# A change to a kernel

A Trainium2 kernel in raw Bass. Each change is traced through the code before it is run; then its result is given, and at the end why.

## The inputs

From the reference program:

~~~python
D_MODEL = 1024
BATCH = 1
SEQ = 512
DEPTH = 1
MIX_WIDTH = D_MODEL
SSM_WIDTH = MIX_WIDTH // 2
ATTN_WIDTH = MIX_WIDTH - SSM_WIDTH
SSM_GROUP = 16
SSM_GROUPS = SSM_WIDTH // SSM_GROUP
SSM_STATE = 64
HEAD_DIM = 64
N_HEADS = ATTN_WIDTH // HEAD_DIM
IDX_HEADS = 8
IDX_DIM = 64
TOPK_MAX = 256
QBLOCK = 32
NUM_BUCKETS = 32
MAX_DISTANCE = 128
EPS = 1e-6
DT_MIN = 1e-3
DT_MAX = 1e-1
SPLITS = (SSM_WIDTH, SSM_WIDTH, ATTN_WIDTH, ATTN_WIDTH, ATTN_WIDTH, ATTN_WIDTH,
          IDX_HEADS * IDX_DIM, IDX_DIM, IDX_HEADS)
IN_WIDTH = 2 * SSM_WIDTH + 4 * ATTN_WIDTH + IDX_HEADS * IDX_DIM + IDX_DIM + IDX_HEADS
RET_HEADS = 4
RET_DK = 128
RET_DV = 256
RET_CHUNK = 128
GLA_HEADS = 4
GLA_DK = 128
GLA_DV = 256
GLA_RANK = 16
GLA_TAU = 16.0
GLA_LOG_GATE_MIN = -1.0
GLA_CHUNK = 64
SWA_Q_HEADS = 16
SWA_KV_HEADS = 4
SWA_HEAD_DIM = 64
SWA_WINDOW = 128
N_BRANCH = 3
BRANCH_WIDTH = RET_HEADS * RET_DV
D_FF = -(-8 * D_MODEL // (3 * 256)) * 256
NORM_EPS = 1e-6
GN_EPS = 1e-5
def setup_inputs(seed=0):
    out = dict(first_inputs(seed))
    for name, value in second_inputs(seed + 1).items():
        if name != "x":
            out[name + "_2"] = value
    return out
def setup_inputs(seed=0):
    import zlib
    import numpy as np
    out = dict(_drawn_inputs(seed))
    spreads = {}
    factors = {'rel_bias': 2.826,
     'norm_g': 4.743,
     'b_ada': 7.967,
     'q_gain': 8.0,
     'k_gain': 8.0,
     'a_re': 64.0,
     'a_im': 64.0,
     'log_dt': 64.0,
     'b_re': 64.0,
     'b_im': 64.0,
     'c_re': 64.0,
     'c_im': 64.0,
     'b_glu': 64.0,
     'ret_norm_b_2': 18.232,
     'attn_sinks_2': 51.139,
     'norm_mix_post_2': 4.848,
     'ret_norm_w_2': 7.289,
     'gla_w_alpha2_2': 3.169,
     'gla_b_alpha_2': 8.0,
     'gla_norm_w_2': 6.835,
     'norm_ffn_pre_2': 3.573,
     'norm_ffn_post_2': 4.953}
    for name, (base, spread) in spreads.items():
        noise = np.random.default_rng([zlib.crc32(name.encode()), seed]).standard_normal(out[name].shape)
        drawn = base * np.exp(spread * noise) if base else spread * noise
        out[name] = __import__('jax').numpy.asarray(drawn.astype(out[name].dtype))
    for name, factor in factors.items():
        out[name] = (out[name] * factor).astype(out[name].dtype)
    return out
~~~

## The kernel

This version passes the check below. Parts that the changes do not touch are left out, as marked.

~~~python
from contextlib import ExitStack
import numpy as np
import concourse.bass as bass
from concourse import mybir
P = 128
SEQ = 512
D = 1024
KT = D // P
TT = SEQ // P
WC = 256
EPS_RMS = 1e-6
EPS_GN = 1e-5
GROUPS, GCH, NSTATE = 32, 16, 64
PAIRS = GROUPS // 2
STEPS = 8
CHUNKS = SEQ // STEPS
HEADS = 8
TOPK = 128
BUCKET_STARTS = [0, 1, 2, 3, 4, 5, 6, 7, 8, 9, 10, 11, 12, 13, 14, 15, 16, 19, 21, 24, 27, 31, 35,
                 40, 46, 52, 59, 67, 77, 87, 99, 113]
BIAS_LEN = 640
D_FF = 2816
FT = D_FF // P
NEG_MASKED, NEG_TAKEN, NEG_BETWEEN, NEG_LOGIT = -2e38, -3e38, -2.5e38, -1e30
GLA_CHUNK = 64
TURN = 6.283185
ROUNDER = 12582912.0
VEC_SIZES = [("c", 8), ("norm_g", 8), ("b_ada", 24), ("q_gain", 1), ("k_gain", 1), ("b_glu", 4),
             ("norm_mix_pre", 8), ("norm_mix_post", 8), ("ret_w", 8), ("ret_b", 8), ("gla_b", 4),
             ("gla_w", 8), ("norm_ffn_pre", 8), ("norm_ffn_post", 8), ("sinks", 16)]
VEC = {}
_at = 0
for _name, _n in VEC_SIZES:
    VEC[_name] = (_at, _at + _n)
    _at += _n
VECS = _at
def _cols(name, c0, n, kt=KT, row0=0):
    return [(name, row0, kt, [(c0 + i * WC, WC)]) for i in range(n // WC)]
KV2 = 7184
def swa_heads(m):
    return 8 * (m // 4) + m % 4, 8 * (m // 4) + 4 + m % 4
STAGES = [
    ("ada_shift_scale", [t for i in range(4) for c in (0, 1024) for t in _cols("w_ada", c + i * WC, WC)]),
# ... lines 44 to 61 left out
    ("merge2", [t for p in range(4) for t in _cols("w_in2", 9744 + p * WC, WC)
                + _cols("w_branch2", p * WC, WC)]),
# ... lines 64 to 68 left out
    ("merge0", [t for p in range(4) for t in _cols("w_in2", 7696 + p * WC, WC)
                + _cols("w_branch0", p * WC, WC)]),
    ("gla_g", _cols("w_in2", 5120, 1024)),
    ("merge1", [t for p in range(4) for t in _cols("w_in2", 8720 + p * WC, WC)
                + _cols("w_branch1", p * WC, WC)]),
    ("out2", _cols("w_out2", 0, 1024)),
    ("ffn_up", [t for p in range(D_FF // WC) for t in _cols("w_gate", p * WC, WC)
                + _cols("w_up", p * WC, WC)]),
    ("ffn_down", [("w_down", k * D, min(KT, FT - k * KT), [(c * WC, WC)])
# ... lines 78 to 82 left out
RAW_SLOTS = 3
# ... lines 84 to 98 left out
class Group:
    def __init__(self, index, kts, split0):
        self.g = index
# ... lines 102 to 122 left out
def hybrid_blocks(nc, wstream, xT, vecs, consts, head_rows, onehot, rel_bias, ssm_vec, ssm_b, ssm_c, d_skip,
# ... lines 124 to 126 left out
    G, STREAM = plan()
    SPLIT_TILES = sum(kind == "split" for kind, _, _ in STREAM)
    SPLIT_AT = [i for i, (kind, _, _) in enumerate(STREAM) if kind == "split"]
# ... lines 130 to 134 left out
    with ctx:
# ... lines 136 to 145 left out
        def sem(name):
            return ctx.enter_context(nc.semaphore(name))
# ... lines 148 to 165 left out
        (w_raw,), (w_lo,) = views([("room_w", [P, RAW_SLOTS, KT, WC], f32)],
                                  [("w_raw", [P, RAW_SLOTS, KT, WC], f32)], [("w_lo", [P, RAW_SLOTS, KT, WC], f32r)])
        w_hi = sb("w_hi", [P, 2, KT, WC], f32r)
# ... lines 169 to 179 left out
        (h_hi, h_lo, win_re, win_im, bb_re, bb_im, b_re, b_im, c_re, c_im, sv, pw_re, pw_im, tmp, btab, mrow, grow, silu_g, silu_w,
# ... lines 181 to 184 left out
         gq, gk, gv, kdT, ebl, ga, al2, rst, la, lb, eb, kd, am, st, mo, w_wide, g_hi, g_lo) = placed(
            (H0, "h_hi", [P, KT, SEQ], f32r), (H0 + 16 * K, "h_lo", [P, KT, SEQ], f32r),
            (F0 + 16 * K, "win_re", [P, PAIRS, P], f32), (F0 + 24 * K, "win_im", [P, PAIRS, P], f32),
            *[(F0 + 82 * K + i * K, n, [P, PAIRS, GCH], f32)
              for i, n in enumerate(("bb_re", "bb_im", "b_re", "b_im", "c_re", "c_im"))],
# ... lines 190 to 197 left out
            *[(X0 + 4 * K * i, n, [P, PAIRS, CHUNKS], f32) for i, n in enumerate(("xa", "xb", "ga_", "gb_"))],
# ... lines 199 to 215 left out
            (F0 + 68 * K, "svd", [P, TT, WC], f32), (F0 + 72 * K, "lg", [P, 2, 4, 256], f32),
# ... lines 217 to 223 left out
            *[(F0 + (64 + 2 * i) * K, n, [GCH if n in ("ga", "al2") else P, SEQ], f32)
              for i, n in enumerate(("ga", "al2", "rst", "la", "lb", "eb", "kd"))],
            (F0 + 95 * K, "am", [P, TT, P], f32), (F0 + 88 * K, "st", [P, 7, 256], f32),
            (F0 + 32 * K, "mo", [P, KT, SEQ], f32), (F0 + 90 * K, "w_wide", [P, KT, WC], f32r),
# ... lines 228 to 231 left out
        raw_loaded = [sem(f"raw_loaded{i}") for i in range(RAW_SLOTS)]
        raw_used = sem("raw_used")
        w_high = sem("w_high")
        w_low = sem("w_low")
# ... lines 236 to 247 left out
        ki_copied, ki_doubled, wi_ready, wi_row, wi_psum, mod_row, gate_row = sem("ki_copied"), sem("ki_doubled"), sem("wi_ready"), sem("wi_row"), sem("wi_psum"), sem("mod_row"), sem("gate_row")
        az_ready, tanh_ready, tanh_used = sem("az_ready"), sem("tanh_ready"), sem("tanh_used")
        x_act, kr_psum, k_ready, heads_loaded = sem("x_act"), sem("kr_psum"), sem("k_ready"), sem("heads_loaded")
        silu_zero, c_ready, ada_done, mod_ready = sem("silu_zero"), sem("c_ready"), sem("ada_done"), sem("mod_ready")
        setup_trig, trig_ready = sem("setup_trig"), sem("trig_ready")
        turns_ready, rotation_ready = sem("turns_ready"), sem("rotation_ready")
        win_ready, wint_psum, wint_act, wint_dve = sem("win_ready"), sem("wint_psum"), sem("wint_act"), sem("wint_dve")
        cl_ready, strip_psum, strip_act, strip_dve = sem("cl_ready"), sem("strip_psum"), sem("strip_act"), sem("strip_dve")
        strip_ready, toep_zero, toep_loaded = sem("strip_ready"), sem("toep_zero"), sem("toep_loaded")
        bias_psum, bias_copied, bias_stored, bias_loaded = sem("bias_psum"), sem("bias_copied"), sem("bias_stored"), sem("bias_loaded")
        u_act, u_stored, ut_loaded = sem("u_act"), sem("u_stored"), sem("ut_loaded")
        x_psum, state_ready, y_psum, y_act, y_dve = sem("x_psum"), sem("state_ready"), sem("y_psum"), sem("y_act"), sem("y_dve")
        zt_psum, z_ready, sig_ready, sig_used = sem("zt_psum"), sem("z_ready"), sem("sig_ready"), sem("sig_used")
        copied_act, copied_dve = sem("copied_act"), sem("copied_dve")
        rel_psum, relu_ready, rel_used = sem("rel_psum"), sem("relu_ready"), sem("rel_used")
        lg_psum, lg_ready, p_exp, p_norm = sem("lg_psum"), sem("lg_ready"), sem("p_exp"), sem("p_norm")
        lg_read, pt_psum, pt_ready, pv_psum, pv_read = sem("lg_read"), sem("pt_psum"), sem("pt_ready"), sem("pv_psum"), sem("pv_read")
# ... lines 265 to 271 stand in the diff
        gkd_ready, gkdT_psum, gkdT_ready, gla_loaded = sem("gkd_ready"), sem("gkdT_psum"), sem("gkdT_ready"), sem("gla_loaded")
        kv_psum, kv_read = sem("kv_psum"), sem("kv_read")
        merged_ready, mo_ready, x2_ready, dn_ready = sem("merged_ready"), sem("mo_ready"), sem("x2_ready"), sem("dn_ready")
        end_done = sem("end_done")
        y_tile, out_ready, out_stored = sem("y_tile"), sem("out_ready"), sem("out_stored")
        block = ctx.enter_context(nc.Block())
        STATS = ["norm0", "q", "k", "norm1", "post1", "norm2", "post2"]
        sizes = {"norm0": 8, "q": 4, "k": 4, "norm1": 8, "norm2": 8, "post1": 8, "post2": 8}
        PRESUM = ("norm0", "norm1", "post1", "norm2", "post2")
        SQ0, ROOT = {}, {}
        for i, name in enumerate(STATS):
            SQ0[name] = sum(sizes[n] for n in STATS[:i])
            ROOT[name] = i
        def v(name, m):
            a, _ = VEC[name]
            return vec[:, a + m:a + m + 1]
# ... lines 288 to 307 left out
        def end_cols(t):
            return slice(t * HALF, t * HALF + HALF)
        def narrow(x):
            return x.rearrange("p k c -> p (k c)")[:, 0:KT * N_IDX].rearrange("p (k c) -> p k c", c=N_IDX)
        def w_low_of(sl):
            return w_lo[:, SPLIT_AT[sl] % RAW_SLOTS, :, :]
# ... lines 314 to 333 left out
        REL_BANKS = (5, 6, 7, 3)
        LG_BANKS, PT_BANKS, PV_BANK = (3, 4), (5, 6), 7
        SL_BANKS, ST_BANKS, SV_BANK = (3, 4), (5, 6), 7
        SC_BANKS, O_BANKS, KV_BANKS = (3, 4), (5, 6), (3, 4)
        GO_BANKS, GS_BANK, GZ_BANK = (6, 7), 5, 7
        TURN_BANK = 7
        by_token = sqb[:, :, :].rearrange("p a (t c) -> p (a t) c", c=256)
        nroot, nrstd = small[:, 8:8 + TT], small[:, 12:12 + TT]
        bn, mv = small[:, 0:24].rearrange("p (t c) -> p t c", c=6), small[:, 24:32].rearrange("p (t c) -> p t c", c=2)
        hroot, hrstd = small[:, 32:36], small[:, 36:40]
        def kv_tile(n):
            return bank[KV_BANKS[n % 2]][:, n // 2 % 2 * 256:n // 2 % 2 * 256 + 256]
        def swa_at(n):
            return n // 8, n // 2 % TT, n % 2
        def merge_step(j):
            i, half = j // 2, j % 2
# ... lines 350 to 355 stand in the diff
            SIG[name] = n_sig
            n_sig += n
        PT_END = [32 + sum(1 if swa_at(m)[1] == 0 else 2 for m in range(n + 1)) for n in range(16)]
# ... lines 359 to 366 stand in the diff
        RET_FILL = [(gr, half) for name in ("ret_q", "ret_k", "ret_v") for gr in G[name] for half in range(2)]
        MERGE_FILL = {n: [(gr, half) for gr in G[f"merge{n}"] for half in range(2)] for n in (0, 2)}
        @block.sync
        def _(sp):
            for t, src in ((vec[:, :], vecs), (oh[:, :], onehot), (rb[:, :], rel_bias), (dsk[:, :], d_skip)):
                sp.dma_start(t, src).then_inc(in_small, 16)
            sp.dma_start(sv[:, 0:3, :], ssm_vec).then_inc(in_ssm, 16)
            for i in range(4):
                sp.dma_start(xr[:, 2 * i:2 * i + 2, :], xT[:, 2 * i:2 * i + 2, :]).then_inc(in_x[i], 16)
            sp.dma_start(cst[:, :], consts).then_inc(in_cst, 16)
            for i, (kind, n, (_, _, kt, _)) in enumerate(STREAM):
                if i == 3:
                    for t, src in ((b_re[:, :, :], ssm_b[0]), (b_im[:, :, :], ssm_b[1])):
                        sp.dma_start(t, src).then_inc(in_b, 16)
                if i == 10:
                    for t, src in ((c_re[:, :, :], ssm_c[0]), (c_im[:, :, :], ssm_c[1])):
# ... lines 383 to 386 left out
                if i >= RAW_SLOTS:
                    was, k, _ = STREAM[i - RAW_SLOTS]
# ... lines 389 to 392 left out
                if i == 8:
                    sp.dma_start(narrow(w_raw[:, i % RAW_SLOTS]),
                                 wstream[i][:, 0:KT * N_IDX].rearrange("p (t c) -> p t c", c=N_IDX)
                                 ).then_inc(raw_loaded[i % RAW_SLOTS], 16)
                    continue
                sp.dma_start(w_raw[:, i % RAW_SLOTS, 0:kt, :],
                             wstream[i][:, 0:kt * WC].rearrange("p (t c) -> p t c", c=WC)
                             ).then_inc(raw_loaded[i % RAW_SLOTS], 16)
# ... lines 401 to 407 left out
        def _(pool):
# ... lines 409 to 423 left out
                pool.dma_start(bass.AP(u_dram, (STEPS - 1 - step) * GCH * GROUPS * CHUNKS,
                                       [[CHUNKS, P // GCH], [GROUPS * CHUNKS, GCH], [P // GCH * CHUNKS, 4], [1, CHUNKS]]),
                               uf[:, :, step, :]).then_inc(u_stored, 16)
            pool.wait_ge(u_stored, 16 * STEPS)
            pool.dma_start(ut[:, :, :].rearrange("p g k -> p (g k)"), u_dram.ap()).then_inc(ut_loaded, 16)
            pool.wait_ge(rel_used, 32)
            pool.dma_start(sgb[0:HEADS, 0, :], head_rows).then_inc(heads_loaded, 16)
            pool.wait_ge(strip_ready, 1)
            pool.wait_ge(toep_zero, 1)
            for s in range(STEPS):
                r = (STEPS - 1 - s) * GCH
                pool.dma_start(toep[r:r + GCH, :, s * GCH:P],
                               strip[:, :, 0:P - s * GCH]).then_inc(toep_loaded, 16)
            pool.wait_ge(state_ready, 1)
            pool.memset(silu_g[:, :, :], 0.0).then_inc(silu_zero, 1)
            pool.wait_ge(y_psum, 4)
# ... lines 440 to 445 stand in the diff
            pool.dma_start(x1_dram, xr[:, :, :].rearrange("p t n -> p (t n)")).then_inc(x1_stored, 16)
            pool.wait_ge(act_low, AT["y0"] + 8)
            pool.dma_start(rst[:, :], reset).then_inc(gla_loaded, 16)
            pool.dma_start(al2[:, :], alpha2).then_inc(gla_loaded, 16)
            pool.wait_ge(x1_stored, 16)
            pool.wait_ge(act_low, AT["merged"] + 8)
            pool.dma_start(xr[:, :, :].rearrange("p t n -> p (t n)"), x1_dram).then_inc(x1_back, 16)
            pool.wait_ge(x1_back, 16)
        @block.tensor
        def _(pe):
            def mm(out, lhsT, rhs, start, stop):
                return pe.matmul(out, lhsT, rhs, start=start, stop=stop)
            def gemm_half(gr, half, kind, hi, lo, k0=0, permuted=False, need=None, count=1, counts=None,
                          ready=act_low, fill=None, quarters=None):
                kt, s = gr.kts[0], gr.s
                bk = pbanks(gr)[half]
                if uses(gr, half):
                    pe.wait_ge(bank_free[bk], uses(gr, half))
                if quarters is None:
                    pe.wait_ge(w_low, s + 1)
                wh, wl = hi_of(s), w_low_of(s)
                if kind == "fm":
                    c = slice(half * P, half * P + P)
# ... lines 469 to 478 left out
                else:
                    for t in (2 * half, 2 * half + 1):
                        out = bank[bk][:, (t % 2) * WC:(t % 2) * WC + WC]
                        for k in range(kt):
                            a = k0 + k
                            if need is not None and t == 0:
                                pe.wait_ge(act_low, need + k + 1)
                            if permuted:
                                ah, al = (x[:, a, t:SEQ:4] for x in (hi, lo))
                            else:
                                ah, al = (x[:, a, t * P:t * P + P] for x in (hi, lo))
                            mm(out, ah, wh[:, k, :], k == 0, False)
                            mm(out, ah, wl[:, k, :], False, False)
                            ins = mm(out, al, wh[:, k, :], False, k == kt - 1)
                            if fill is not None and k % 4 == 3 and (t % 2 == 0 or k < 4):
                                fill(2 * (t % 2) + k // 4)
                ins.then_inc(group_done, count)
            def gemm_unit(gr, half, k, hi, lo):
                s = gr.s
                bk = pbanks(gr)[half]
# ... lines 499 to 504 stand in the diff
                mm(out, wh[:, k, c], hi[:, k, :], k == 0, False)
                mm(out, wh[:, k, c], lo[:, k, :], False, False)
                ins = mm(out, wl[:, k, c], hi[:, k, :], False, k == KT - 1)
                if k == KT - 1:
                    ins.then_inc(group_done, 1)
            def gemm(gr, kind, hi, lo, k0=0, permuted=False, need=None, between=None, counts=None):
                gemm_half(gr, 0, kind, hi, lo, k0, permuted, need, counts=counts)
                if between is not None:
                    between()
                gemm_half(gr, 1, kind, hi, lo, k0, permuted, need)
            def gemm_long(gr, hi, lo, need):
                b = pbanks(gr)
                for half in range(2):
                    pe.wait_ge(bank_free[b[half]], uses(gr, half))
                n_tiles, k_all, k_at = len(gr.kts), sum(gr.kts), 0
                for j, kt in enumerate(gr.kts):
                    s = gr.s + j
                    pe.wait_ge(w_low, s + 1)
                    wh, wl = hi_of(s), w_low_of(s)
                    for half in range(2):
                        c = slice(half * P, half * P + P)
# ... lines 526 to 541 left out
            def ada_groups(name, i, lhs, out):
                tile, raw = G[name][i]
                pe.wait_ge(raw_loaded[tile % RAW_SLOTS], 16 * (tile // RAW_SLOTS + 1))
                for k in range(KT):
                    rows = slice(k % 4 * 32, k % 4 * 32 + 32)
                    ins = mm(out[rows, :], lhs[:, k, :], w_raw[:, tile % RAW_SLOTS, k, :], k < 4, k >= 4)
# ... lines 548 to 566 left out
            def presummed(name):
                pe.wait_ge(root_ready, ROOT[name])
                pe.wait_ge(presum_ready, PRESUM.index(name) + 1)
# ... lines 570 to 594 left out
            for i in range(8):
                ada_groups("ada_shift_scale", i, silu_w, bank[4 + i // 2][:, i % 2 * WC:i % 2 * WC + WC])
# ... lines 597 to 614 left out
            pe.wait_ge(w_low, gr.s + 1)
            wh, wl = narrow(w_hi[:, gr.s % 2]), narrow(w_low_of(gr.s))
# ... lines 617 to 631 left out
            def input_turns(part):
                if part == 0:
                    pe.wait_ge(win_ready, 1)
                src = (win_re, win_im)[part]
                for b in range(4):
                    if part:
# ... lines 638 to 644 left out
            def relevance(i0, i1):
                for i in range(i0, i1):
                    qt, h = i // 8, i % 8
                    hp = slice((h % 2) * 64, (h % 2) * 64 + 64)
# ... lines 649 to 679 left out
            for w, gr in enumerate(G["q"]):
# ... lines 681 to 703 left out
            def output_strips():
                for i in range(4):
                    for part in range(2):
                        bb, cl = ((bb_re, cl_re), (bb_im, cl_im))[part]
                        for q in range(4):
                            for r in range(2):
                                rows = slice(64 * r, 64 * r + 64)
                                out = bank[5 + r][32 * q:32 * q + GCH, i * P:i * P + P]
                                ins = mm(out, bb[rows, 4 * q + i, :], cl[rows, 4 * q + i, 0:P], part == 0, part == 1)
# ... lines 713 to 736 left out
            for i in range(2):
                ada_groups("ada_gate", i, silu_g, bank[3][:, i * WC:i * WC + WC])
            pe.wait_ge(state_ready, 1)
            pe.wait_ge(toep_loaded, 16 * STEPS)
            for q in range(4):
                pe.wait_ge(k_ready, q + 1)
                for i in range(4):
                    j = 4 * q + i
                    outs = [bank[4 + q][64 * r:64 * r + 64, i * P:i * P + P] for r in range(2)]
                    for g, cl in ((ga_, cl_re), (gb_, cl_im)):
                        for r in range(2):
                            rows = slice(64 * r, 64 * r + 64)
# ... lines 749 to 753 left out
            ada_groups("ada_gate", 2, silu_g, bank[3][:, 0:WC])
# ... lines 755 to 763 left out
            ada_groups("ada_gate", 3, silu_g, bank[3][:, WC:2 * WC])
# ... lines 765 to 770 left out
            def logits(j):
# ... lines 772 to 774 left out
                for r in range(2):
                    rows = slice(64 * r, 64 * r + 64)
# ... lines 777 to 795 left out
                    for r in range(2):
                        c = (2 * p + r) * 64
                        ins = mm(bank[PV_BANK][64 * r:64 * r + 64, p * P:p * P + P], v32[:, s, c:c + 64],
                                 pT[:, r, s, :], s == 0, s == qt)
                        if s == qt:
                            ins.then_inc(pv_psum, 1)
            logits(0)
            gemm_half(*GATE_HALVES[0], "fm", h_hi, h_lo)
            unit = 0
            for j in range(16):
                if j + 1 < 16:
                    logits(j + 1)
                transposes(j)
                if j:
                    values(j - 1)
                for _ in range(GATE_UNITS[j]):
# ... lines 812 to 817 stand in the diff
            pe.wait_ge(pv_read, 4)
            gemm_half(G["swa_k"][0], 0, "fm", g_hi, g_lo, need=0, ready=gain_low)
            last_stats("norm1")
            gemm_half(G["swa_k"][0], 1, "fm", g_hi, g_lo)
            gemm(G["swa_q"][0], "fm", g_hi, g_lo)
            for w in range(1, 4):
                gemm(G["swa_q"][w], "fm", h_hi, h_lo, need=AT["norm1"] if w == 1 else None)
            gemm(G["swa_v"][0], "tm", h_hi, h_lo)
            pe.wait_ge(copied_act, 5)
            pe.wait_ge(copied_dve, 5)
            def swa_logits(n):
                p, qb, hf = swa_at(n)
                if n:
                    pe.wait_ge(lg_read, 32 + 4 * n)
                k0 = max(qb - 1, 0) * P
                w = (qb + 1) * P - k0
                for i in range(2):
                    for r in range(2):
                        rows = slice(64 * r, 64 * r + 64)
# ... lines 837 to 919 left out
            for w, gr in enumerate(G["ret_g"]):
# ... lines 921 to 935 left out
            for h, gr in enumerate(G["gla_v"]):
# ... lines 937 to 945 left out
            def chunk_states(h, n0, n1):
                for n in range(n0, n1):
                    pr = slice((n % 2) * 64, (n % 2) * 64 + 64)
# ... lines 949 to 957 left out
            for h in range(4):
# ... lines 959 to 969 left out
                for e in range(2):
# ... lines 971 to 973 left out
                    for n in range(max(4 * e, 1), 4 * e + 4):
                        rows = slice(n % 2 * 64, n % 2 * 64 + 64)
# ... lines 976 to 989 left out
            for i, gr in enumerate(G["merge1"]):
# ... lines 991 to 994 left out
            for w, gr in enumerate(G["out2"]):
# ... lines 996 to 1002 left out
            wide = [(gr, half, hi_of(gr.s), w_low_of(gr.s)) for gr, half in
                    ((G["ffn_up"][0], 0), (G["ffn_up"][0], 1), (G["ffn_up"][1], 0))]
            pe.wait_ge(w_low, G["ffn_up"][1].s + 1)
# ... lines 1006 to 1008 left out
            for k in range(KT):
                pe.wait_ge(act_low, AT["norm2"] + k + 1)
                for gr, half, wh, wl in wide:
                    out, c = bank[pbanks(gr)[half]][:, :], slice(half * P, half * P + P)
# ... lines 1013 to 1018 left out
            pe.wait_ge(presum_ready, PRESUM.index("norm2") + 1)
# ... lines 1020 to 1024 left out
            def end_stats(t):
                s0 = SQ0["post2"] + 6 + 2 * t
                pe.wait_ge(root_ready, ROOT["post2"] + t)
                pe.wait_ge(presum_ready, PRESUM.index("post2") + 1)
                if t:
                    pe.wait_ge(out_ready, KT)
                tiles = [(stat_bank("post2")[:, i:i + 1], slice(i * P, i * P + P)) for i in (2 * t, 2 * t + 1)]
                for i, (out, c) in enumerate(tiles):
                    mm(out, rstd[:, c], ones[:, 0:1], i == 0, False)
                for half in range(2):
                    pe.wait_ge(sq_ready, s0 + half + 1)
                    for i, (out, c) in enumerate(tiles):
# ... lines 1037 to 1042 left out
            for t in range(2):
                for half in range(2):
                    pe.wait_ge(bank_free[end_bank(t, half)], end_uses(t, half))
                for j, kt in enumerate(gr.kts):
                    wh, wl = hi_of(gr.s + j), w_low_of(gr.s + j)
                    pe.wait_ge(w_low, gr.s + j + 1)
                    for half in range(2):
                        c = slice(half * P, half * P + P)
# ... lines 1051 to 1064 left out
        def _(act):
# ... lines 1066 to 1071 left out
            def split_high(s):
                if s >= SPLIT_TILES:
                    return
                i = SPLIT_AT[s]
                kt = STREAM[i][2][2]
                act.wait_ge(raw_loaded[i % RAW_SLOTS], 16 * (i // RAW_SLOTS + 1))
                if s >= 2 and s not in WIDE:
                    act.wait_ge(*tile_used(s - 2))
                if s == 0:
                    act.copy(narrow(hi_of(s)), narrow(w_raw[:, i % RAW_SLOTS])).then_inc(w_high, 1)
                    return
                act.copy(hi_of(s)[:, 0:kt, :], w_raw[:, i % RAW_SLOTS, 0:kt, :]).then_inc(w_high, 1)
# ... lines 1084 to 1094 left out
            def root_of(name, n, e=0):
# ... lines 1096 to 1098 left out
                act.activation(root[:, :], stat_bank(name)[:, :], ACT.Sqrt, bias=eps[:, e:e + 1],
                               scale=1.0 / n).then_inc(root_ready, 1)
# ... lines 1101 to 1113 left out
            settle(act.activation(btab[:, 0:320], bank[4][0:HEADS, 0:320], ACT.Copy, scale=-1.0))
            act.activation(btab[:, 320:640], bank[5][0:HEADS, 0:320], ACT.Copy, scale=-1.0).then_inc(bias_copied, 1)
# ... lines 1116 to 1129 left out
            act.activation(nroot, bank[3][:, 0:TT], ACT.Sqrt, bias=eps[:, 0:1], scale=1.0 / D).then_inc(root_ready, 1)
            settle(act.activation(warm[:, :], eps[:, 0:1], ACT.Sin))
            modulation_row(0)
            def half_turn(x, turn):
                settle(act.activation(x, turn, ACT.Sin, scale=-0.5 * TURN))
            def sine(x):
                act.activation(x, x, ACT.Sin, scale=-TURN)
            def cosine(x):
                settle(act.activation(x, x, ACT.Square, scale=2.0 ** 0.5))
                return act.activation(x, x, ACT.Identity, scale=-1.0, bias=ones[:, 0:1])
# ... lines 1140 to 1150 left out
            def evacuate(gr, half, dst, scale=1.0):
                bk = pbanks(gr)[half]
                act.wait_ge(group_done, 2 * gr.g + half + 1)
                act.activation(dst, bank[bk][:, :], ACT.Copy, scale=scale).then_inc(bank_free[bk], 1)
                act.wait_ge(bank_free[bk], freed(gr, half))
            def evacuate_tm(gr, half, dst):
                bk = pbanks(gr)[half]
                act.wait_ge(group_done, 2 * gr.g + half + 1)
                act.copy(dst, bank[bk][:, :].rearrange("p (t c) -> p t c", c=WC)).then_inc(bank_free[bk], 1)
# ... lines 1160 to 1165 left out
            act.activation(sqb[64:64 + HEADS, 0, :], bank[bk[0]][64:64 + HEADS, :], ACT.Copy,
                           scale=float(HEADS) ** -0.5).then_inc(wi_row, 1)
# ... lines 1168 to 1171 left out
            for w, gr in enumerate(G["q_idx"]):
# ... lines 1173 to 1176 left out
            def input_turned(part):
                dst = (win_re, win_im)[part]
                for b in range(4):
                    act.wait_ge(wint_psum, 4 * part + b + 1)
                    act.copy(dst[:, 4 * b:4 * b + 4, :],
                             bank[4 + b][:, :].rearrange("p (i c) -> p i c", c=P)).then_inc(wint_act, 1)
            for w, gr in enumerate(G["ssm_u"]):
# ... lines 1184 to 1223 left out
            act.activation(toep[:, :, :], ones[:, 0:1, None].to_broadcast([P, GROUPS, P]), ACT.Copy, scale=0.0)\
# ... lines 1225 to 1227 left out
            act.activation(stat[:, 4, :], bank[4][:, 0:32], ACT.Sqrt, bias=eps[:, 0:1],
                           scale=1.0 / 64).then_inc(root_ready, 1)
# ... lines 1230 to 1232 left out
            for half in range(2):
                for i, (dst, bk) in enumerate(((ga_, 4 + half), (gb_, 6 + half))):
# ... lines 1235 to 1251 left out
            act.activation(stat[:, 0, :], bank[3][:, 0:32], ACT.Sqrt, bias=eps[:, 0:1],
                           scale=1.0 / 64).then_inc(root_ready, 1)
            for w, gr in enumerate(G["v"]):
                if w == 0:
                    evacuate_tm(gr, 0, v32[:, 0:2, 0:WC])
                    evacuate_tm(gr, 1, v32[:, 2:4, 0:WC])
# ... lines 1258 to 1260 left out
                for half in range(2):
# ... lines 1262 to 1264 left out
                    evacuate_tm(gr, half, v32[:, 2 * half:2 * half + 2, w * WC:(w + 1) * WC])
# ... lines 1266 to 1291 left out
            for w, gr in enumerate(G["glu"]):
# ... lines 1293 to 1302 left out
            def probabilities(i):
                qt = i // 8
                act.wait_ge(lg_ready, i + 1)
                act.activation(prob(i, qt), prob(i, qt), ACT.Exp, scale=-1.0,
                               bias=stat[:, 1, i:i + 1], accum_out=stat[:, 2, i:i + 1]).then_inc(p_exp, 1)
            def turned_copy(i):
                qt, r = i // 8, i % 2
                act.wait_ge(pt_psum, i + 1)
                if i >= 2:
                    act.wait_ge(pv_psum, i - 1)
                act.copy(pT[:, r, 0:qt + 1, :],
                         bank[PT_BANKS[r]][:, 0:P * (qt + 1)].rearrange("p (s c) -> p s c", c=P))\
                   .then_inc(pt_ready, 1)
            def gate_high(n, part):
                s = GATE_TILES[n].s
                i = SPLIT_AT[s]
                if part == 0:
                    act.wait_ge(raw_loaded[i % RAW_SLOTS], 16 * (i // RAW_SLOTS + 1))
                    act.wait_ge(*tile_used(s - 2))
                ks = slice(4 * part, 4 * part + 4)
# ... lines 1323 to 1328 stand in the diff
                act.wait_ge(group_done, 2 * gr.g + half + 1)
                settle(act.copy((az, sz)[n // 4][:, n % 4, :], bank[bk][:, :]))
                act.nop().then_inc(bank_free[bk], 1)
            def gate_silu(x, ms):
                for m in ms:
                    ins = act.activation(x[:, m, :], x[:, m, :], ACT.Silu)
                ins.then_inc(az_ready, 1)
            def gate_tanh(m):
                if m >= 2:
                    act.wait_ge(tanh_used, m - 1)
                act.activation((root, rstd)[m % 2][:, :], az[:, m, :], ACT.Tanh, scale=0.5).then_inc(tanh_ready, 1)
            def attn_kept(qt):
                act.wait_ge(pv_psum, 8 * qt + 8)
                act.copy(q32[:, :, qt * P:qt * P + P],
                         bank[PV_BANK][:, :].rearrange("p (c q) -> p c q", q=P)).then_inc(pv_read, 1)
            def attn_high(qt):
# ... lines 1345 to 1353 left out
            ahead(GATE_TILES[0])
# ... lines 1355 to 1382 left out
            for w, gr in enumerate(G["out1"]):
                ahead(gr)
                for m in (2 * w, 2 * w + 1):
                    act.wait_ge(x1_done, m + 1)
                    act.activation(g_hi[:, m, :], xr[:, m, :], ACT.Identity, scale=v("norm_mix_pre", m))\
# ... lines 1388 to 1396 left out
            def copies(name, dst, scale=1.0):
                for w, gr in enumerate(G[name]):
                    ahead(gr)
                    evacuate(gr, 0, dst[:, 2 * w, :], scale)
# ... lines 1401 to 1407 left out
            def gated(name, n, after={}):
                for w, gr in enumerate(G[name]):
# ... lines 1410 to 1457 left out
            def fill_copy(n):
# ... lines 1459 to 1461 left out
                else:
                    w = (n - 8) // 2
                    evacuate_tm(gr, half, rv[:, 2 * half:2 * half + 2, w * WC:(w + 1) * WC])
# ... lines 1465 to 1485 left out
            def head_kept(h, e):
                act.wait_ge(ot_psum, 2 * h + e + 1)
                act.activation(on[:, 2 * h + e, :], bank[TURN_BANK][:, :], ACT.Identity, scale=v("ret_w", 2 * h + e),
# ... lines 1489 to 1517 left out
            for h, gr in enumerate(G["gla_v"]):
# ... lines 1519 to 1521 left out
                settle(act.activation(lb[:, :], lb[:, :], ACT.Exp, scale=-1.0))
# ... lines 1523 to 1525 left out
                act.activation(la[:, :], lb[:, :], ACT.Exp, scale=-1.0).then_inc(gexp_ready, 1)
                evacuate_tm(gr, 0, gv[:, 0:2, h * WC:(h + 1) * WC])
# ... lines 1528 to 1531 left out
            for h in range(4):
# ... lines 1533 to 1540 left out
                act.activation(hroot[:, :, None], bn[:, :, 0:1], ACT.Sqrt, bias=eps[:, 0:1], scale=1.0 / 256)\
                   .then_inc(hroot_ready, 1)
                merge_gate(0, 4 * h + 2)
                for e in range(2):
                    act.wait_ge(ot_psum, 8 + 2 * h + e + 1)
                    act.activation(on[:, 2 * h + e, :], bank[GO_BANKS[e]][:, :], ACT.Identity,
                                   scale=v("gla_w", 2 * h + e)).then_inc(on_ready, 1)
            gated("gla_g", 1)
            for i, gr in enumerate(G["merge1"]):
# ... lines 1550 to 1558 left out
            for w, gr in enumerate(G["out2"]):
# ... lines 1560 to 1574 left out
            act.activation(nroot, stat_bank("post1")[:, 0:TT], ACT.Sqrt, bias=eps[:, 0:1], scale=1.0 / D)\
               .then_inc(root_ready, 1)
            act.wait_ge(group_done, done("out2", 3))
            for m in range(KT):
                act.wait_ge(x2_ready, m + 1)
                act.activation(h_hi[:, m, :], xr[:, m, :], ACT.Identity, scale=v("norm_ffn_pre", m)).then_inc(act_high, 1)
# ... lines 1581 to 1583 left out
            for i, gr in enumerate(G["ffn_up"]):
                if i == 0 or i > 2:
                    ahead(G["ffn_up"][max(i, 2)])
                if i % 2 == 0:
                    for half in range(2):
                        m = i + half
                        act.wait_ge(gate_ready, m + 1)
# ... lines 1591 to 1595 left out
            for w, gr in enumerate(G["ffn_down"]):
# ... lines 1597 to 1606 left out
            for t in range(2):
# ... lines 1608 to 1614 left out
                act.activation(nroot[:, 2 * t:2 * t + 2], stat_bank("post2")[:, 2 * t:2 * t + 2], ACT.Sqrt,
                               bias=eps[:, 0:1], scale=1.0 / D).then_inc(root_ready, 1)
        @block.vector
        def _(dve):
# ... lines 1619 to 1655 left out
            def split_low(s):
                if s >= SPLIT_TILES:
                    return
                i = SPLIT_AT[s]
                kt = STREAM[i][2][2]
                dve.wait_ge(w_high, s + 1)
                if s == 0:
                    dve.tensor_tensor(narrow(w_low_of(s)), narrow(w_raw[:, i % RAW_SLOTS]),
                                      narrow(hi_of(s)).bitcast(f32), ALU.subtract).then_inc(w_low, 1)
                    return
                dve.tensor_tensor(w_low_of(s)[:, 0:kt, :], w_raw[:, i % RAW_SLOTS, 0:kt, :],
                                  hi_of(s)[:, 0:kt, :].bitcast(f32), ALU.subtract).then_inc(w_low, 1)
            def split_low_part(s, part):
                i = SPLIT_AT[s]
                if part == 0:
                    dve.wait_ge(w_high, s + 1)
                ks = slice(2 * part, 2 * part + 2)
                ins = dve.tensor_tensor(w_low_of(s)[:, ks, :], w_raw[:, i % RAW_SLOTS, ks, :],
                                        hi_of(s)[:, ks, :].bitcast(f32), ALU.subtract)
                if part == 3:
                    ins.then_inc(w_low, 1)
# ... lines 1677 to 1776 left out
            def input_rows(half):
                js = slice(8 * half, 8 * half + 8)
# ... lines 1779 to 1786 left out
            def output_rows(q0, q1):
                n = STEPS + 1
                for q in range(q0, q1):
                    js = slice(4 * q, 4 * q + 4)
# ... lines 1791 to 1821 left out
            for i in range(4):
                dve.wait_ge(ada_done, i + 1)
                pair = slice(2 * i, 2 * i + 2)
# ... lines 1825 to 1844 left out
            for part in range(4):
                ks = slice(2 * part, 2 * part + 2)
                dve.tensor_tensor(w_low_of(1)[:, ks, :], w_raw[:, SPLIT_AT[1] % RAW_SLOTS, ks, :],
                                  hi_of(1)[:, ks, :].bitcast(f32), ALU.subtract).then_inc(first_low, 1)
            dve.wait_ge(first_low, 4)
            dve.nop().then_inc(w_low, 1)
# ... lines 1851 to 1869 left out
            def select_keys(n):
                nonlocal rounds
                for _ in range(n):
                    qt = 1 + rounds // (TOPK // 8)
                    if qt >= TT:
                        return
                    s = score[:, qt, 0:P * (qt + 1)]
                    settle(dve.max(m8, s))
                    settle(dve.match_replace(s, m8, s, NEG_TAKEN))
                    rounds += 1
                    if rounds % (TOPK // 8) == 0:
                        ts(s, s, NEG_BETWEEN, -NEG_LOGIT, ALU.is_ge, ALU.mult)
            dve.wait_ge(bias_stored, 16)
            for i in range(32):
# ... lines 1884 to 1898 left out
                if i > 16 and (i % 2 or i < 25):
                    select_keys(1)
            ts(score[:, 0, 0:P], causal, NEG_BETWEEN / 2, -NEG_LOGIT, ALU.is_lt, ALU.mult)
            stt(qg[:, :], v("q_gain", 0), -0.125, v("k_gain", 0), ALU.mult, ALU.mult)
            select_keys(6)
# ... lines 1904 to 1907 left out
            def states(half, between=None):
                js = slice(8 * half, 8 * half + 8)
# ... lines 1910 to 1930 left out
            select_keys(2)
            split_low(9)
            dve.wait_ge(strip_act, 8)
            diag = flat[0:GCH, 0:GROUPS * GCH].rearrange("p (g c) -> p g c", c=GCH)
            tt(diag, ident[0:GCH, None, 0:GCH].to_broadcast([GCH, GROUPS, GCH]),
               dsk[:, :, None].to_broadcast([GCH, GROUPS, GCH]), ALU.mult)
            dve.tensor_tensor(strip[:, :, 0:GCH], strip[:, :, 0:GCH], diag, ALU.add).then_inc(strip_ready, 1)
            dve.wait_ge(strip_ready, 1)
            states(1, between=lambda: split_low(10))
            settle(dve.memset(ga_[:, :, 0:1], 0.0))
            dve.memset(gb_[:, :, 0:1], 0.0).then_inc(state_ready, 1)
            select_keys(3)
            dve.wait_ge(root_ready, ROOT["k"] + 1)
            dve.reciprocal(stat[:, 0, :], stat[:, 0, :]).then_inc(rstd_ready, 1)
            select_keys(8)
            for c in range(4):
                dve.wait_ge(kr_psum, c + 1)
                dve.scalar_tensor_tensor(out=k32[:, c, :], in0=k32[:, c, :], scalar=qg[:, 0:1], in1=bank[4 + c][:, :],
                                         op0=ALU.mult, op1=ALU.mult).then_inc(k_ready, 1)
# ... lines 1950 to 1956 stand in the diff
                dve.wait_ge(z_ready, m // 2 * 2 + 2)
                dve.nop().then_inc(act_val, 1)
                low(AT["z"] + m, y_lo[:, 4 + m, :], y_hi[:, 4 + m, :], z32[:, m, :])
            for w, gr in enumerate(G["glu"]):
                ahead(gr)
                for half in range(2):
                    m = 2 * w + half
                    if m < 3:
                        select_keys(1)
                    if m == 1:
                        dve.wait_ge(ada_done, 6)
                        dve.tensor_tensor(modv[:, 16:24], bank[4][:, 0:8], vec[:, a0 + 16:a0 + 24], ALU.add)\
                           .then_inc(mod_ready, 1)
                    dve.wait_ge(sig_ready, m + 1)
                    tt(z32[:, m, :], sgb[:, m % 2, :], z32[:, m, :], ALU.mult)
                    dve.nop().then_inc(sig_used, 1)
# ... lines 1973 to 1988 left out
            def gate_low(n, part):
                s = GATE_TILES[n].s
                i = SPLIT_AT[s]
                if part == 0:
                    dve.wait_ge(w_high, s + 1)
                ks = slice(2 * part, 2 * part + 2)
                ins = dve.tensor_tensor(w_low_of(s)[:, ks, :], w_raw[:, i % RAW_SLOTS, ks, :],
                                        w_hi[:, s % 2, ks, :].bitcast(f32), ALU.subtract)
                if part == 3:
                    ins.then_inc(w_low, 1)
            def by_tile(x):
                return x.rearrange("p (c q) -> p c q", q=P)
            def attn_gated(qt):
                rows = slice(qt * P, qt * P + P)
# ... lines 2003 to 2019 left out
            def attn_low(qt):
                rows, a = slice(qt * P, qt * P + P), y_attn(qt)
                low(a, y_lo[:, 4:8, rows], y_hi[:, 4:8, rows], by_tile(tval[:, a % 2, :]))
            def ssm_gated(m):
                dve.wait_ge(az_ready, 1 + m // 3)
                dve.tensor_tensor(new_val(y_ssm(m)), z32[:, m, :], sz[:, m, :], ALU.mult).then_inc(act_val, 1)
            def ssm_low(m):
                low(y_ssm(m), y_lo[:, m, :], y_hi[:, m, :])
            masked_logits(0)
            masked_logits(1)
            for j in range(16):
                i = 2 * j
                qt = i // 8
                dve.wait_ge(p_exp, i + 2)
                settle(dve.reciprocal(stat[:, 3, i:i + 2], stat[:, 2, i:i + 2]))
                for r in range(2):
                    dve.tensor_scalar(prob(i + r, qt), prob(i + r, qt), stat[:, 3, i + r:i + r + 1], None,
                                      ALU.mult).then_inc(p_norm, 1)
                if j + 1 < 16:
                    masked_logits(i + 2)
# ... lines 2040 to 2045 stand in the diff
                    attn_gated(0)
                    attn_gated(1)
                if j == 11:
                    attn_low(0)
                    attn_low(1)
                if j == 12:
                    attn_gated(2)
                if j == 13:
                    attn_low(2)
            for m in range(4):
                ssm_gated(m)
                if m:
                    ssm_low(m - 1)
            attn_gated(3)
            ssm_low(3)
            attn_low(3)
# ... lines 2062 to 2074 left out
            for w, gr in enumerate(G["out1"]):
# ... lines 2076 to 2114 left out
            def evacuate(gr, dst, scale=None):
                bk = pbanks(gr)[1]
                dve.wait_ge(group_done, 2 * gr.g + 2)
                if scale is None:
                    ins = dve.tensor_copy(dst, bank[bk][:, :])
                else:
                    ins = dve.tensor_scalar(dst, bank[bk][:, :], scale, None, ALU.mult)
                ins.then_inc(bank_free[bk], 1)
                dve.wait_ge(bank_free[bk], freed(gr, 1))
            def evacuate_tm(gr, dst):
                bk = pbanks(gr)[1]
                dve.wait_ge(group_done, 2 * gr.g + 2)
                dve.tensor_copy(dst, bank[bk][:, :].rearrange("p (t c) -> p t c", c=WC)).then_inc(bank_free[bk], 1)
                dve.wait_ge(bank_free[bk], freed(gr, 1))
            def copies(name, dst, signal=None, scale=None):
                for w, gr in enumerate(G[name]):
                    ahead(gr)
                    evacuate(gr, dst[:, 2 * w + 1, :], scale)
                    if signal is not None:
                        dve.nop().then_inc(signal, 1)
            def gated(name, n, on0):
                for w, gr in enumerate(G[name]):
# ... lines 2137 to 2202 left out
            def window_low(n):
                p, qb, hf = swa_at(n)
                m = 4 * p + 2 * hf
                rows = slice(qb * P, qb * P + P)
# ... lines 2207 to 2267 left out
            for h, gr in enumerate(G["gla_v"]):
# ... lines 2269 to 2286 left out
                evacuate_tm(gr, gv[:, 2:4, h * WC:(h + 1) * WC])
# ... lines 2288 to 2327 left out
            for w, gr in enumerate(G["out2"]):
# ... lines 2329 to 2374 left out
            for i, gr in enumerate(G["ffn_up"]):
                if i == 0 or i > 2:
                    ahead(G["ffn_up"][max(i, 2)])
                if i % 2 == 0:
                    for half in range(2):
                        bk = pbanks(gr)[half]
                        dve.wait_ge(group_done, 2 * gr.g + half + 1)
                        dve.tensor_tensor(sgb[:, half, :], bank[bk][:, :], rstd[:, :], ALU.mult).then_inc(gate_ready, 1)
                        dve.wait_ge(gate_ready, i + half + 1)
# ... lines 2384 to 2399 left out
            for w, gr in enumerate(G["ffn_down"]):
# ... lines 2401 to 2438 left out
def lay_out(inputs):
# ... lines 2440 to 2453 left out
    ws = np.zeros((len(TILES), P, KT, WC), np.float32)
    for i, (name, row0, kt, cols) in enumerate(TILES):
# ... lines 2456 to 2459 left out
    index_tile = [i for i, (name, _, _, cols) in enumerate(TILES) if sum(n for _, n in cols) == N_IDX][0]
    packed = ws[index_tile, :, :, 0:N_IDX].reshape(P, KT * N_IDX).copy()
    ws[index_tile].reshape(P, KT * WC)[:, 0:KT * N_IDX] = packed
# ... lines 2463 to 2478 left out
    return {
        "wstream": ws.reshape(len(TILES), P, KT * WC),
# ... lines 2481 to 2498 left out
~~~

## The check

Each version is built for the chip and then run in the instruction-level simulator with its race detector on. The run must end, and the outputs must be finite and agree with the reference within bounds. A version can fail by a data race, a semaphore race, a deadlock, NaN or inf, wrong values, a read of memory that it has not written, or a refusal by the build. The simulator fills memory that was never written with NaN and refuses most reads of bytes that still belong to an earlier tile.

## Change 1, to the kernel above

~~~diff
--- before.py
+++ after.py
@@ -265,7 +265,7 @@
         gain_high, gain_low = sem("gain_high"), sem("gain_low")
         x_reload, x1_done, x1_stored, x1_back = sem("x_reload"), sem("x1_done"), sem("x1_stored"), sem("x1_back")
         sc_psum, a_ready, o_psum, o_copied = sem("sc_psum"), sem("a_ready"), sem("o_psum"), sem("o_copied")
-        gate_ready = sem("gate_ready")
+        gate_ready, gate_negated, gate_summed = sem("gate_ready"), sem("gate_negated"), sem("gate_summed")
         on_ready, dec_loaded = sem("on_ready"), sem("dec_loaded")
         hst_ready, hroot_ready, ot_ready, ot_psum = sem("hst_ready"), sem("hroot_ready"), sem("ot_ready"), sem("ot_psum")
         gz_psum, gz_ready, gsp_ready, gb_ready, gexp_ready = sem("gz_psum"), sem("gz_ready"), sem("gsp_ready"), sem("gb_ready"), sem("gexp_ready")
@@ -350,6 +350,7 @@
             return i, half, 2 * (i // 2) + half
         def prob(i, qt):
             return (sgb, sqb)[i // 2 % 2][:, i % 2, 0:P * (qt + 1)]
+        NEGATED = (2, 3, 4)
         SIG, n_sig = {}, 0
         for name, n in (("glu", 4), ("merge2", 8), ("ret_g", 8), ("merge0", 8), ("gla_g", 8),
                         ("merge1", 8), ("ffn_up", FT)):
@@ -359,8 +360,8 @@
         GATE_HALVES = [(gr, half) for name in ("attn_z", "ssm_z") for gr in G[name] for half in range(2)]
         GATE_TILES = G["attn_z"] + G["ssm_z"] + G["out1"][:1]
         GATE_HIGH = {2: (2, 0), 3: (2, 1), 6: (3, 0), 7: (3, 1), 11: (4, 0), 12: (4, 1)}
-        GATE_LOW = {0: ((1, 0), (1, 1)), 1: ((1, 2), (1, 3)), 4: ((2, 0), (2, 1)), 5: ((2, 2), (2, 3)),
-                    8: ((3, 0), (3, 1)), 9: ((3, 2), (3, 3)), 13: ((4, 0), (4, 1)), 14: ((4, 2), (4, 3))}
+        GATE_LOW = {0: ((1, 0), (1, 1)), 1: ((1, 2), (1, 3))}
+        SELECTED = (2, 4, 5, 6, 8, 9)
         GATE_UNITS = [4] * 8 + [3] * 8
         GATE_DONE = {0: 0, 2: 1, 4: 2, 6: 3, 8: 4, 11: 5, 14: 6, 15: 7}
         GATE_FINISHED = {2: 0, 3: 1, 6: 2, 7: 3}
@@ -440,6 +441,14 @@
             pool.dma_start(bias[:, :, :], bass.AP(
                 bias_rows, P - 1, [[HEADS * BIAS_LEN - 1, P], [BIAS_LEN, HEADS], [1, SEQ]])
                            ).then_inc(bias_loaded, 16)
+            for j, n in enumerate(NEGATED):
+                i = SPLIT_AT[GATE_TILES[n].s]
+                for part in range(2):
+                    ks = slice(4 * part, 4 * part + 4)
+                    pool.wait_ge(gate_negated, 2 * j + part + 1)
+                    pool.dma_start(w_lo[:, i % RAW_SLOTS, ks, :],
+                                   wstream[i].rearrange("p (t c) -> p t c", c=WC)[:, ks, :],
+                                   accum_op=ALU.add).then_inc(gate_summed, 16)
             pool.wait_ge(act_low, AT["y"] + 8)
             pool.dma_start(dec[:, :, :], decay).then_inc(dec_loaded, 16)
             pool.wait_ge(x1_done, KT)
@@ -499,6 +508,8 @@
                 if k == 0:
                     pe.wait_ge(bank_free[bk], uses(gr, half))
                     pe.wait_ge(w_low, s + 1)
+                    if gr in GATE_TILES and GATE_TILES.index(gr) in NEGATED:
+                        pe.wait_ge(gate_summed, 32 * (NEGATED.index(GATE_TILES.index(gr)) + 1))
                 wh, wl = hi_of(s), w_low_of(s)
                 c = slice(half * P, half * P + P)
                 out = bank[bk][:, :]
@@ -812,6 +823,7 @@
                     gemm_unit(*GATE_HALVES[1 + unit // KT], unit % KT, h_hi, h_lo)
                     unit += 1
             values(15)
+            pe.wait_ge(gate_summed, 32 * len(NEGATED))
             for w, gr in enumerate(G["out1"]):
                 gemm(gr, "fm", y_hi, y_lo, need=AT["y"] if w == 0 else None, counts=(4, 5, 6, 7, 8, 8, 8, 8),
                      between=(lambda: presummed("norm1")) if w == 3 else None)
@@ -1323,6 +1335,8 @@
                 ins = act.copy(w_hi[:, s % 2, ks, :], w_raw[:, i % RAW_SLOTS, ks, :])
                 if part == 1:
                     ins.then_inc(w_high, 1)
+                act.activation(w_low_of(s)[:, ks, :], w_raw[:, i % RAW_SLOTS, ks, :], ACT.Copy, scale=-1.0)\
+                   .then_inc(gate_negated, 1)
             def gate_half(n):
                 gr, half = GATE_HALVES[n]
                 bk = pbanks(gr)[half]
@@ -1950,7 +1964,7 @@
                 if c < 3:
                     select_keys(1)
             dve.wait_ge(k_ready, 4)
-            select_keys(11)
+            select_keys(11 - len(SELECTED))
             split_low(G["glu"][0].s)
             dve.wait_ge(zt_psum, 4)
             for m in range(4):
@@ -2040,6 +2054,10 @@
                     masked_logits(i + 3)
                 for part in GATE_LOW.get(j, ()):
                     gate_low(*part)
+                if j == 2:
+                    dve.nop().then_inc(w_low, len(NEGATED))
+                if j in SELECTED:
+                    select_keys(1)
                 if j in GATE_FINISHED:
                     gate_finished(GATE_FINISHED[j])
                 if j == 10:
~~~

### Trace

1. Hunks in order.
 - Semaphores `gate_negated` and `gate_summed` are added.
 - `NEGATED = (2, 3, 4)` is added.
 - `GATE_LOW` keeps only tile 1, and `SELECTED` holds six values of j.
 - Pool issues six accumulating DMAs from `wstream` into `w_lo`, each raising `gate_summed` by 16.
 - `gemm_unit` gains a wait on `gate_summed` of 32*(index+1).
 - PE waits for 96 before `out1`.
 - `gate_high` adds an ACT write of `w_low_of(s)` with scale -1, raising `gate_negated`.
 - DVE moves six `select_keys` rounds into the loop and raises `w_low` by 3 in a nop at j == 2.

2. Arithmetic. `w_raw` and `w_lo` are two views of `room_w`, so both name the same bytes of a slot. `act.copy` to `w_hi` reads the raw half and rounds it to f32r. The next activation reads the same raw bytes and writes `-round(w)` over them. The DMA then adds the original w, which gives w - hi, the old `tensor_tensor` result. The value is right provided both ACT writes round alike, and both are f32r outputs of one engine. Each part covers four of the eight k tiles, so parts 0 and 1 cover the tile.

3. Is the in-place ACT write safe against the preceding ACT copy, which reads those bytes? The second instruction reads nothing the first wrote. It reads that instruction's input itself and overwrites it in place, in the same element order. A fault is not likely.

4. Is the DMA legal? It is issued from `pool`, and the DMA page ties both accumulation and casting to SWDGE. f32 to f32r counts as a cast. Whether the builder takes a cast and an add in one DMA is not stated. The source `wstream[i]` seen as "p (t c) -> p t c" and cut to ks is [P, 4, 256], and the destination has the same shape. Partitions lead in both.

5. Is the DMA ordered after the negation? For j=0, part=0 Pool waits `gate_negated` 1, and for part=1 it waits 2. The last trip (tile 4, part 1) waits 6. `GATE_HIGH` names exactly (2,0), (2,1), (3,0), (3,1), (4,0), (4,1), which is six increments by ACT in order. Tile 1 is absent from `GATE_HIGH`; `ahead(GATE_TILES[0])` splits it high. The printed counts agree.

6. `w_low`. Previously tiles 2, 3 and 4 each gave one increment by `gate_low(…, 3)`; now the nop gives 3. It follows `gate_low(1, 3)` at j = 1, and the j = 2 trip has `settle(dve.reciprocal(...))` between them, so tile 1's increment is complete. Later waits such as s+1 for tile 2 pass early, so they no longer protect `w_hi` or `w_lo`. The `gate_summed` wait has to do that work alone.

7. Selection rounds. The printed calls before the change sum as follows: 12 in the i loop (17 to 24, then 25, 27, 29, 31), then 6, 2, 3, 8, 3, 11 and 3. That is 48, which is three query tiles of 16. Now 42 come before the loop and 6 at j = 2, 4, 5, 6, 8, 9. Tile qt 3 (rounds 33 to 48) is first masked at `masked_logits(24)`, issued on j = 11. The 48th round and its `ts` end at j = 9, with settled work between. Tile 2 is finished at round 32. This holds.

8. When does PE reach the new waits? Units start at half 1. Trips j = 0, 1 do half 1, j = 2, 3 half 2, and j = 4, 5 half 3. At j = 6 the first unit of half 4 (tile 2) waits `gate_summed` >= 32. Half 5 takes j = 8, 9 and part of 10; tile 3 then starts at j = 10 and waits for 64. Before `out1` PE waits for 96, the total, which only all six completions can meet.

9. Can the wait for 32 be met by anything other than tile 2's two DMAs? The third DMA (tile 3, part 0) needs only `pool.wait_ge(gate_negated, 3)`. Pool never waits on `gate_summed`. ACT gives the third increment in `gate_high(3, 0)` at j = 6, after `raw_loaded` and `tile_used(s - 2)`. That last one is tile 1, whose group finishes on PE at the end of j = 5, before PE's wait for 32.

10. Does some other wait hold ACT's j = 6 work behind PE's wait? `probabilities(14)` needs logits(7), issued on PE at j = 6 before the units. `turned_copy(12)` and `turned_copy(13)` need transposes(6) and `pv_psum` 11 and 12, given by values(5), also before the units. `GATE_DONE` 6 is half 3, finished at j = 5. The exact body order is in left-out lines, but none of the printed dependencies for j = 6 needs half 4. So DMA 3 can be in flight while PE still waits for 32 and DMAs 1 and 2 are unfinished.

11. Consequence. The DMA page says that all 16 engines post their +1 independently, that DMAs of one queue do not complete in order, and that two in-flight DMAs on one semaphore can let a threshold pass early. For instance 16 from DMA 1, 12 from DMA 2 and 4 from DMA 3 meet 32 while parts of tile 2 still hold -hi. The same pattern repeats at 64, where DMA 5 waits for `gate_negated` 5. ACT gives that at j = 11 after tile 2's use, and PE waits for 64 from j = 10.

12. How does the printed code treat partial counts elsewhere? `in_x[i]` and `raw_loaded[i]` are separate semaphores per load, while `u_stored` and `toep_loaded` are awaited only at their totals (16*STEPS). `gate_summed` is the new case that waits on intermediate values with later DMAs unordered.

13. Remaining places. SP's refill of a slot is in left-out lines. PE's last reads follow 96 for tile 4. A deadlock does not show: ACT's negations depend on PE work that precedes each PE wait.

14. Weighing. Values, counts and key selection close. The fault found is the wait for 32, and then 64, on a semaphore that the next tile's DMA may raise concurrently. A semaphore race is the forecast, met first at tile 2's unit. The doubt is whether the detector treats DMAs of the Pool queue as ordered; a lesser doubt is a build refusal of the casting accumulate.

Verdict before the run: it fails with a semaphore race (chance of passing: 32 in 100).

### Result

The version failed with a semaphore race.

~~~text
SemaphoreRace: Pool (I-397) increments semaphore 218:gate_summed from 32 to 48 and is not ordered after PE (I-1943)'s wait for it >= 32, which can be met by Pool (I-393) (incremented it to 16), Pool (I-395) (incremented it to 32) and also by Pool (I-395) (incremented it to 32) and this update: on hardware the wait may pass after either.
~~~

## Trying a fix

Step 11 found it: I-393 and I-395 are tile 2's two DMAs, I-397 is tile 3's first, raising `gate_summed` 32 to 48, and I-1943 is PE's wait for 32. Pool must wait for each tile's sums before issuing the next, which also covers 64.

~~~diff
--- before.py
+++ after.py
@@ -443,4 +443,6 @@
                            ).then_inc(bias_loaded, 16)
             for j, n in enumerate(NEGATED):
+                if j:
+                    pool.wait_ge(gate_summed, 32 * j)
                 i = SPLIT_AT[GATE_TILES[n].s]
                 for part in range(2):
~~~

Pool now issues tile 3 after the count 32 and tile 4 after 64, so every uncounted increment follows the counted ones. No semaphore is added and each new wait needs only DMAs already issued, so it closes no cycle by itself. What remains is a second fault behind the first: the left-out refill wait, or the values of the accumulating cast into `w_lo`. Chance of passing: 80 in 100.

The patched version passed the check.

The pass confirms that holding each tile's DMAs behind the earlier tiles' totals satisfies the check at 32 and at 64; neither of the two added waits was tested alone, and nothing ran on a chip. The patch cures the fault without a further semaphore. It gives up overlap: tile 3's sums can no longer be in flight with tile 2's, nor tile 4's with tile 3's.

## Why change 1 failed

The rule comes from the DMA page: only a full count shows that the data has landed, since the engines of a DMA finish independently. A wait for part of the total of a semaphore that DMAs raise is therefore sound only if each uncounted increment is ordered after the wait, or after the increments it counted. Before the change `gate_low` wrote each tile's low half on DVE and its last part raised `w_low`, with no DMA between. By that page a chip could be harmed: PE could multiply by `-hi` where `w - hi` was due (not run).

The trace in hindsight. The forecast was right. Steps 9 to 11 decided it. Step 12 is false on one point: `raw_loaded` has one semaphore per slot (`RAW_SLOTS = 3`), not per load, and the waits for `16 * (i // RAW_SLOTS + 1)` do name intermediate values. This does not touch the forecast.

Step 11's "The same pattern repeats at 64" is unproven. PE waits for 64 at unit 40, in j = 10, while logits(12) is issued in j = 11. If ACT's left-out body runs work that needs logits(12) before `gate_high(4, 0)`, the fifth DMA is ordered after that wait. The message names only the wait for 32, and the patched version orders both places, so its pass does not tell them apart.

Step 10 also rested on left-out ACT lines; the message bears it out. The first result settles that being issued from Pool without a wait does not give the checker the order it needs. The patched version settles step 4's build doubt and, for the simulator only, steps 3, 6 and 7.

To carry over. When several DMAs share one semaphore and a wait names less than the final total, check that every DMA it does not count is issued only after that wait or after the DMAs it counts have completed; otherwise the increments of such a DMA can fill the count. One cure is to wait for the running total before issuing the next group; another is to give each awaited group its own semaphore.
